# A change to a kernel

A Trainium2 kernel in Tile. Each change is traced through the code before it is run; then its result is given, and at the end why.

## The inputs

From the reference program:

~~~python
D_MODEL = 1024
BATCH = 1
SEQ = 2048
DEPTH = 1
CHUNK = 64
MEM_LEN = 256
FOX_HEADS = 8
FOX_HEAD_DIM = 64
FOX_WIDTH = FOX_HEADS * FOX_HEAD_DIM
POOL_WIDTH = D_MODEL - FOX_WIDTH
POOL_WINDOWS = (2, 4, 8, 16)
POOL_GROUPS = len(POOL_WINDOWS)
POOL_GROUP_DIM = POOL_WIDTH // POOL_GROUPS
IN_COLS = 3 * FOX_WIDTH + POOL_WIDTH + FOX_HEADS
MEM_HEADS = 4
MEM_HEAD_DIM = 128
MEM_WIDTH = MEM_HEADS * MEM_HEAD_DIM
D_FF = ((-(-8 * D_MODEL // 3) + 255) // 256) * 256
Q_BLOCK = 128
EPS = 1e-6
kernel_name = "fox_pool_hybrid_encoder"
_drawn_inputs = setup_inputs
def setup_inputs(seed: int = 0) -> dict:
    key = jax.random.key(seed)
    ks = jax.random.split(key, 24)
    f32 = jnp.float32
    D = D_MODEL
    def nrm(k, shape, fan_in):
        return jax.random.normal(k, shape, f32) * (fan_in ** -0.5)
    def gain(k, shape):
        return 1.0 + 0.05 * jax.random.normal(k, shape, f32)
    return {
        "x": jax.random.normal(ks[0], (BATCH, SEQ, D), f32),
        "mem": jax.random.normal(ks[1], (BATCH, MEM_LEN, D), f32),
        "g_mix": gain(ks[2], (DEPTH, D)),
        "w_in": nrm(ks[3], (DEPTH, D, IN_COLS), D),
        "b_forget": 3.0 + 0.5 * jax.random.normal(ks[4], (DEPTH, FOX_HEADS), f32),
        "g_q_fox": gain(ks[5], (DEPTH, FOX_HEAD_DIM)),
        "g_k_fox": gain(ks[6], (DEPTH, FOX_HEAD_DIM)),
        "w_pool": nrm(ks[7], (DEPTH, POOL_GROUPS, POOL_GROUP_DIM, POOL_GROUP_DIM), POOL_GROUP_DIM),
        "pool_scale": gain(ks[8], (DEPTH, POOL_WIDTH)),
        "w_out": nrm(ks[9], (DEPTH, D, D), D),
        "g_mem_q": gain(ks[10], (DEPTH, D)),
        "g_mem_kv": gain(ks[11], (DEPTH, D)),
        "w_mem_q": nrm(ks[12], (DEPTH, D, MEM_WIDTH), D),
        "w_mem_kv": nrm(ks[13], (DEPTH, D, 2 * MEM_WIDTH), D),
        "g_q_mem": gain(ks[14], (DEPTH, MEM_HEAD_DIM)),
        "g_k_mem": gain(ks[15], (DEPTH, MEM_HEAD_DIM)),
        "w_mem_out": nrm(ks[16], (DEPTH, MEM_WIDTH, D), MEM_WIDTH),
        "g_ffn": gain(ks[17], (DEPTH, D)),
        "w_gate_up": nrm(ks[18], (DEPTH, D, 2 * D_FF), D),
        "w_down": nrm(ks[19], (DEPTH, D_FF, D), D_FF),
    }
def setup_inputs(seed=0):
    import zlib
    import numpy as np
    out = dict(_drawn_inputs(seed))
    spreads = {}
    factors = {'g_q_fox': 6.075,
     'g_k_fox': 5.966,
     'g_mem_q': 8.0,
     'g_mem_kv': 8.0,
     'g_q_mem': 8.0,
     'g_k_mem': 8.0,
     'g_ffn': 8.0}
    for name, (base, spread) in spreads.items():
        noise = np.random.default_rng([zlib.crc32(name.encode()), seed]).standard_normal(out[name].shape)
        drawn = base * np.exp(spread * noise) if base else spread * noise
        out[name] = __import__('jax').numpy.asarray(drawn.astype(out[name].dtype))
    for name, factor in factors.items():
        out[name] = (out[name] * factor).astype(out[name].dtype)
    return out
~~~

## The kernel

This version passes the check below. Parts that the changes do not touch are left out, as marked.

~~~python
from contextlib import ExitStack
import concourse.bass as bass
import concourse.tile as tile
from concourse import mybir
from concourse.masks import make_identity
from concourse._compat import with_exitstack
F32 = mybir.dt.float32
F32R = mybir.dt.float32r
AF = mybir.ActivationFunctionType
ALU = mybir.AluOpType
AX = mybir.AxisListType
PSUM = bass.MemoryType.PSUM
DRAM = bass.MemoryType.DRAM
P = 128
S = 2048
D = 1024
KD = D // P
NT = S // P
# ... lines 19 to 25 left out
MW = MH * P
FF = 2816
NF = FF // P
# ... lines 29 to 33 left out
def block_kernel(ctx: ExitStack, tc: tile.TileContext, x, xT, memT, cols, rows, w_qkvf, w_p, w_pool, w_out,
                 w_mem_q, w_mem_kv, w_mem_out, w_gu, w_down, g_ffn_row, out):
    nc = tc.nc
    EN = mybir.EngineType
    in_order = lambda *more: tc.manual_schedule(engines={EN.PE, *more})
    act, dve, pool, pe, sp = nc.scalar, nc.vector, nc.gpsimd, nc.tensor, nc.sync
    def opened(stack, name, bufs=1, **kw):
# ... lines 41 to 43 left out
    def sub_hi(lo, src, hi, eng=None):
        (eng or dve).tensor_tensor(out=lo, in0=src, in1=f(hi), op=ALU.subtract)
    def mm3(ps, st, mv, first, last, goes_on=False):
        (sh, sl), (mh, ml) = st, mv
        pe.matmul(ps, lhsT=sh, rhs=mh, start=first, stop=False, skip_group_check=goes_on)
        pe.matmul(ps, lhsT=sh, rhs=ml, start=False, stop=False, skip_group_check=goes_on)
        pe.matmul(ps, lhsT=sl, rhs=mh, start=False, stop=last, skip_group_check=goes_on)
# ... lines 51 to 58 left out
    dr = opened(ctx, "dr", space=DRAM)
# ... lines 60 to 91 left out
    h2d = [dr.tile([P, D], F32, name=f"h2d{n}") for n in range(NT)]
    xTk = xT.rearrange("(k p) t -> p k t", p=P)
    B = 256
# ... lines 95 to 102 left out
    class Slots:
# ... lines 104 to 106 left out
        def take(self, dt):
            n = self.free.pop(0)
            return n, self.pl.tile(self.shape, dt, tag=f"{self.name}{n}", name=f"{self.name}{n}", bufs=1)
    xsl = Slots(xp, [P, 2, B], "xl", 9)
    xlow = []
    def x_load(b, src=xTk, qs=range(4)):
        while len(xlow) > 4:
            xsl.free.append(xlow.pop(0))
        tiles = []
# ... lines 116 to 120 left out
    def x_split(tiles, part=None, qs=range(4)):
        for q in qs:
# ... lines 123 to 130 left out
            m, lo = xsl.take(F32R)
# ... lines 132 to 140 left out
        act.activation(hi, raw, AF.Copy, scale=gain)
        dve.scalar_tensor_tensor(out=lo, in0=raw, scalar=gain, in1=f(hi), op0=ALU.mult, op1=ALU.subtract)
    def split(hi, lo, raw, gain=None, eng=None):
        if gain is None:
            act.copy(hi, raw)
            sub_hi(lo, raw, hi, eng)
        else:
            split_gain(hi, lo, raw, gain)
# ... lines 149 to 153 left out
    with ExitStack() as c0:
# ... lines 155 to 157 left out
        def token_sums(part):
            ssp = tpp.tile([P, 2], F32, tag="ss", name="ss", bufs=1)
            for j in range(2):
                for c in range(2):
                    pe.matmul(ssp[:, j:j + 1], lhsT=part[:, c, j * P:(j + 1) * P], rhs=ones[:, 0:1], start=c == 0,
# ... lines 163 to 170 left out
        first = in_order(EN.DVE, EN.Activation, EN.Pool, EN.SP)
        first.__enter__()
# ... lines 173 to 178 left out
        def load_kv(k):
            wk[k] = w_in_hi(k, F32)[:, :2 * MW]
            sp.dma_start(wk[k], w_mem_kv[k * P:(k + 1) * P, :])
        def split_kv(k):
            t_ = slab(k % 3, dt=F32R)
            hi, lo = t_[:, :2 * MW], t_[:, 2 * MW:]
            split(hi, lo, wk[k], g_mem_kv[:, k:k + 1])
            return hi, lo
        def load_w_in(k):
            n, raw = wsl.take(F32) if k < KD - 1 else (None, slab(3))
            w_raw[k] = n, raw[:, :QKVF]
            sp.dma_start(w_raw[k][1], w_qkvf[k * P:(k + 1) * P, :])
        def split_w_in(k):
            n, raw = w_raw[k]
            whi[k] = w_in_hi(k, F32R)
            wlo[k] = wsl.take(F32R)[1]
            split(whi[k][:], wlo[k][:], raw, g_mix[:, k:k + 1])
            wsl.free.append(n)
# ... lines 197 to 201 left out
        mpart = xp.tile([P, 2, B], F32, tag="part", name="part", bufs=1)
        mr = cst.tile([P, 2], F32, name="mr")
        for k in range(KD):
# ... lines 205 to 210 left out
            for m in range(2):
                ms_ = slice(m * P, (m + 1) * P)
                for a in range(2):
                    as_ = slice(a * MW, (a + 1) * MW)
                    mm3(kv[m][a][:], (mh[:, ms_], ml[:, ms_]), (wh[:, as_], wl[:, as_]), k == 0, k == KD - 1)
# ... lines 216 to 224 left out
            if k == 5:
                part = xp.tile([P, 2, B], F32, tag="part", name="part", bufs=1)
                x_split(xt, part[:])
# ... lines 228 to 232 left out
        mks, msk = ([zp.tile([P, MH, P], F32, tag="st", name="mks", bufs=4) for _ in range(2)] for _ in range(2))
# ... lines 234 to 236 left out
        for n in range(2, 4):
            sp.dma_start(mkvd[n], f(mkv[n]))
        kvs.close()
        def mem_key_norms():
            for m in range(2):
                act.activation(msk[m][:], mks[m][:], AF.Square)
                ms = zp.tile([P, MH], F32, tag="mkms", name="mkms", bufs=2)
                dve.tensor_reduce(out=ms[:], in_=msk[m][:], axis=AX.X, op=ALU.add)
# ... lines 245 to 248 left out
        def mem_keys():
            for m in range(2):
# ... lines 251 to 253 left out
                ms_ = slice(m * P, (m + 1) * P)
                split_gain(mkh[:, :, ms_], mkl[:, :, ms_], tp[:], gk_mem)
            for n in range(2):
                sp.dma_start(mkvd[n], f(mkv[n]))
        with ExitStack() as c1:
            zpp = opened(xstack, "zpp", space=PSUM)
            def project(i, j, hs, ls, ns, k_outer=False):
                zps = {n: zpp.tile([P, ZB], F32, tag="z", name="zps", bufs=4) for n in ns}
                ts = slice(j * P, (j + 1) * P)
                for k, n in ([(k, n) for k in range(KD) for n in ns] if k_outer else [(k, n) for n in ns for k in range(KD)]):
                    sl = slice(n * ZB, (n + 1) * ZB)
                    mm3(zps[n][:], (hs[k][:, ts], ls[k][:, ts]), (whi[k][:, sl], wlo[k][:, sl]), k == 0, k == KD - 1)
# ... lines 266 to 271 left out
            ssp = token_sums(part)
# ... lines 273 to 277 left out
            def normed_heads(i, z):
# ... lines 279 to 283 left out
                sp.dma_start(vd[:, :, i, :].rearrange("h p c -> p h c"), vq[:, :1024].rearrange("p (h c) -> p h c", h=H))
                dve.tensor_tensor(out=fl[:, :, i], in0=z[:, 1536:1544], in1=bfor, op=ALU.add)
# ... lines 286 to 289 left out
                dve.tensor_reduce(out=ms[:], in_=qf, axis=AX.X, op=ALU.add)
# ... lines 291 to 304 left out
            def to_heads(i, zr, qs):
                for q in qs:
# ... lines 307 to 312 left out
                    sp.dma_start(qkT[q][:, :, i * P:(i + 1) * P].rearrange("h p t -> p h t"), st[:])
            wp = opened(lstack, "wp")
            def project_p(hs, ls, zs, ks):
                per = NG // len(zs)
                for k, g in ([(k, g) for k in ks for g in range(NG)] if per == 1 else
                             [(k, g) for g in range(NG) for k in ks]):
                    mm3(zs[g // per][:, g % per], (wph[k][:, g * P:(g + 1) * P], wpl[k][:, g * P:(g + 1) * P]),
                        (hs[k], ls[k]), k == 0, k == KD - 1)
            def load_w_p(pl, k):
# ... lines 322 to 324 left out
                sp.dma_start(w_raw[k], w_p[k * P:(k + 1) * P, :])
            def split_w_p(k):
                split(wph[k][:], wpl[k][:], w_raw[k], g_mix[:, k:k + 1])
# ... lines 328 to 330 left out
            for b in range(NB):
                hs, ls = x_parts(xt)
                for j in range(2):
# ... lines 334 to 340 left out
                    else:
# ... lines 342 to 346 left out
                        if j == 0:
                            ssp = token_sums(part)
                        zps.update(project(i, j, hs, ls, range(1, 4)))
# ... lines 350 to 356 left out
                    if j == 0:
                        if b + 1 < NB:
                            part = xp.tile([P, 2, B], F32, tag="part", name="part", bufs=1)
                            x_split(xt, part[:])
# ... lines 361 to 365 left out
            zs = [zpp.tile([P, 2, B], F32, tag="z", name="zp", bufs=4) for _ in range(NG)]
            to_heads(NT - 2, zr, (3,))
# ... lines 368 to 377 left out
            to_heads(NT - 1, zr, range(4))
            first.__exit__(None, None, None)
    cdr = cd[:].rearrange("(h i) t -> h (i t)", h=H)
    def load_values(h):
        v = hp.tile([P, NT, P], F32R, tag="v", name="v", bufs=2)
        sp.dma_start(f(v[:]), vd[h])
        return v
    def load_head(h, pl, queue=sp):
# ... lines 386 to 393 left out
    with xstack:
        wq_ = opened(xstack, "wo_pool", side="right")
        pt = opened(xstack, "pt", side="right")
        def load_split(pl, src, name, eng=None):
            hi = pl.tile([P, 512], F32R, name=name + "h")
            lo = pl.tile([P, 512], F32R, name=name + "l")
            raw = zp.tile([P, 4, P], F32, tag="st", name="wr", bufs=4)
            sp.dma_start(raw[:] if len(src.shape) == 3 else raw[:].rearrange("p a c -> p (a c)"), src)
            split(hi[:], lo[:], raw[:].rearrange("p a c -> p (a c)"), eng=eng)
            return hi, lo
# ... lines 404 to 415 left out
        def windows(b, zs, rb, prev):
            pT = pt.tile([P, NG, HIS + B], F32, tag="pT", name="pT", bufs=2)
            if prev is None:
                pool.memset(pT[:, :, :HIS], 0.0)
            else:
                dve.tensor_copy(pT[:, :, :HIS], prev[:, :, B:B + HIS])
            per = NG // len(zs)
            for i, z in enumerate(zs):
# ... lines 424 to 427 left out
            for st in range(NG):
# ... lines 429 to 431 left out
                dve.tensor_tensor(out=nx[:, st:, lead:], in0=cur[:, st:, lead:],
                                   in1=cur[:, st:, lead - sh:HIS + B - sh], op=ALU.add)
                dve.scalar_tensor_tensor(out=mixed[:, st], in0=nx[:, st, HIS:], scalar=1.0 / (2 * sh),
                                         in1=pT[:, st, HIS:], op0=ALU.mult, op1=ALU.subtract)
                if b == 0:
                    dve.tensor_tensor(out=mixed[:, st, :HIS], in0=nx[:, st, HIS:2 * HIS], in1=pinv[:, st],
                                      op=ALU.mult)
                    dve.tensor_tensor(out=mixed[:, st, :HIS], in0=mixed[:, st, :HIS], in1=pT[:, st, HIS:2 * HIS],
                                      op=ALU.subtract)
# ... lines 441 to 446 left out
        def pooled(mxh, mxl):
            poh = pt.tile([P, NG, B], F32R, tag="poh", name="poh")
            pol = pt.tile([P, NG, B], F32R, tag="pol", name="pol")
            for i in range(2):
                op = zpp.tile([P, 2, B], F32, tag="z", name="op", bufs=4)
                for j in range(2):
                    g = 2 * i + j
                    mm3(op[:, j], (wph2[:, g], wpl2[:, g]), (mxh[:, g], mxl[:, g]), True, True)
# ... lines 455 to 458 left out
        def out_pool(b, poh, pol):
            for j in range(2):
                i = 2 * b + j
                ts = slice(j * P, (j + 1) * P)
                xr = pt.tile([P, D], F32, tag="xr", name="xr", bufs=4)
                sp.dma_start(xr[:], x[i * P:(i + 1) * P, :])
                for a in range(2):
                    ps = tpp.tile([P, 512], F32, tag="tp", name="oo", bufs=3)
                    for g in range(NG):
                        mm3(ps[:], (poh[:, g, ts], pol[:, g, ts]), (wop[g, a][0][:], wop[g, a][1][:]),
                            g == 0, g == NG - 1)
                    as_ = slice(a * 512, (a + 1) * 512)
                    dve.tensor_tensor(out=xr[:, as_], in0=ps[:], in1=xr[:, as_], op=ALU.add)
                pool.dma_start(h1d[i][:], xr[:])
        def cumulated():
            HN = H * NT
# ... lines 475 to 480 left out
            dve.scalar_tensor_tensor(out=e[:], in0=mn[:], scalar=2.0, in1=flv, op0=ALU.mult, op1=ALU.subtract)
            act.activation(e[:], e[:], AF.Exp)
            act.activation(e[:], e[:], AF.Ln, bias=ones[:, 0:1], scale=1.0)
            dve.tensor_tensor(out=e[:], in0=mn[:], in1=e[:], op=ALU.subtract)
            tots = pt.tile([P, H, NT], F32, name="tots")
            car = pt.tile([P, H, NT], F32, name="car")
# ... lines 487 to 490 left out
            for i in range(1, NT):
                pool.tensor_tensor(out=car[:, :, i:i + 1], in0=car[:, :, i - 1:i], in1=tots[:, :, i - 1:i], op=ALU.add)
            yield
            loc = tpp.tile([P, HN], F32, tag="ss", name="loc", bufs=1)
            pe.matmul(loc[:], lhsT=utri[:], rhs=e[:], start=True, stop=True)
            dve.tensor_tensor(out=e[:], in0=loc[:], in1=car[:].rearrange("p h i -> p (h i)"), op=ALU.add)
            yield
# ... lines 498 to 500 left out
            sp.dma_start(cd[:], mn[:])
            yield
        with in_order():
            prev, mxs, pos, cum = None, {}, {}, cumulated()
            for n in range(NB + 2):
                if n < NB:
# ... lines 507 to 509 left out
                    else:
                        zs = [zpp.tile([P, 2, B], F32, tag="z", name="zp", bufs=4) for _ in range(2)]
# ... lines 512 to 523 left out
                    if 1 <= n <= 3:
                        next(cum)
                    prev, *mxs[n] = windows(n, zs, rb, prev)
                if n == 5:
                    head0 = load_head(0, hpa)
                if n == NB:
                    lstack.close()
                    hp = opened(hps, "hp")
                    v0 = load_values(0)
                if n - 2 >= 0:
                    out_pool(n - 2, *pos.pop(n - 2))
                if 0 <= n - 1 < NB:
                    pos[n - 1] = pooled(*mxs.pop(n - 1))
# ... lines 537 to 545 left out
    def load_cat(i):
        c = hp.tile([P, NT, P], F32R, tag="v", name="v", bufs=2)
        cats[i] = c[:, :NG], c[:, NG:2 * NG], f(c[:, 2 * NG:3 * NG])
        sp.dma_start(cats[i][2], catT[i // 4][:, i % 4 * P:(i % 4 + 1) * P].rearrange("(k p) t -> p k t", p=P))
    def split_cat(i):
        hi, lo, raw = cats[i]
        dve.tensor_copy(hi, raw)
        sub_hi(lo, raw, hi)
    with ExitStack() as c0:
# ... lines 555 to 560 left out
        def later(n, fn):
            due.append([n, fn])
# ... lines 563 to 568 left out
        def score_items(unit):
# ... lines 570 to 574 left out
            for q in range(4):
# ... lines 576 to 578 left out
                unit["rows"].append(s)
                cm = hp.tile([P, 512], F32, tag="cm", name="cm", bufs=3)
                w_ = (q + 1) * P
                pool.affine_select(out=cm[:, :w_], in_=cb[:, 512 * b:512 * b + w_], pattern=[[-1, w_]],
                                   compare_op=ALU.is_ge, fill=BIG, base=q * P, channel_multiplier=1)
                mx = tpool.tile([P, 5], F32, tag="mx", name="mx", bufs=8)
                for c in range(b + 1):
                    w = min(512, n - 512 * c)
                    wn = max(256, w)
                    cs = slice(512 * c, 512 * c + w)
                    ps = sps.tile([P, 512], F32, tag="s", name="sps", bufs=3)
                    for a, kk in enumerate((kh, kl)):
                        pe.matmul(ps[:, :wn], lhsT=qs[:, i * P:(i + 1) * P], rhs=kk[:, 512 * c:512 * c + wn],
                                  start=(a == 0), stop=(a == 1))
                    dve.tensor_tensor_reduce(out=s[:, cs], in0=ps[:, :w], in1=(cm[:, :w] if c == b else cb[:, cs]),
                                             scale=1.0, scalar=BIG, op0=ALU.add, op1=ALU.min, accum_out=mx[:, c:c + 1])
                    if c == b:
                        ng = mx[:, 4:5] if b else mx[:, 0:1]
                        if b:
                            later(3, lambda mx=mx, ng=ng: dve.tensor_reduce(out=ng, in_=mx[:, :b + 1], axis=AX.X,
                                                                             op=ALU.min))
                        def expo(s=s, l=l, q=q, ng=ng, n=n, g=0):
                            w2 = min(1024, n - 1024 * g)
                            sl = slice(1024 * g, 1024 * g + w2)
# ... lines 603 to 606 left out
                    yield True
            later(EX + X2 + INV, lambda: inverse(unit))
        def inverse(unit):
# ... lines 610 to 612 left out
            pool.tensor_tensor(out=li[:], in0=l[:, :, 0], in1=l[:, :, 1], op=ALU.add)
            dve.reciprocal(li[:], li[:])
            sp.dma_start(ld[4 * h + b].rearrange("q t -> t q"), li[:])
            later(BACK, lambda: inverse_back(unit))
        def inverse_back(unit):
            h, b = unit["u"]
            unit["lb"] = lbs = tpool.tile([DH, 512], F32, tag="lbs", name="lbs", bufs=3)
            sp.dma_start(lbs[:], ld[4 * h + b].rearrange("q t -> (q t)").partition_broadcast(DH))
        def finish(unit, acc):
# ... lines 622 to 624 left out
            dve.tensor_tensor(out=fo[:], in0=acc[:DH, :], in1=fo[:], op=ALU.add)
# ... lines 626 to 631 left out
        def value_items(unit):
# ... lines 633 to 637 left out
            state = dict(n=0)
# ... lines 639 to 643 left out
            def step(flush=False):
# ... lines 645 to 649 left out
            for j in range(nk):
# ... lines 651 to 660 left out
                sl = slice(q0 * P, 512)
# ... lines 662 to 672 left out
                wait.append([lag, (j, qa, ph, pl)])
                step()
                yield True
            def drain():
                step(True)
# ... lines 678 to 680 left out
        units = [dict(u=(h, b)) for h in range(H) for b in range(NT // 4)]
# ... lines 682 to 685 left out
        def load_w_of():
            parts = halves(hpa)
            for n, (hi, lo) in enumerate(parts):
                wof[n // 2, n % 2] = hi, lo
                def load(n=n, hi=hi, lo=lo):
                    g, a = n // 2, n % 2
                    raw = spool.tile([P, 512], F32, tag="s0", name="wofr", bufs=4)
                    sp.dma_start(raw[:], w_out[g * P:(g + 1) * P, a * 512:(a + 1) * 512])
                    later(14, lambda: split(hi, lo, raw[:], eng=pool))
                later(4 + 4 * n, load)
        def load_w_q():
            parts = halves(hpb)
            for c in range(4):
                raw = spool.tile([P, 1024], F32, tag="s1", name="wqr", bufs=4)
                sp.dma_start(raw[:].rearrange("p (k c) -> p k c", k=2),
                             w_mem_q[c * 2 * P:(c + 1) * 2 * P, :].rearrange("(k p) c -> p k c", p=P))
                for n in range(2 * c, 2 * c + 2):
                    wq[n] = hi, lo = parts[n]
                    job = lambda hi=hi, lo=lo, n=n, v=raw[:, n % 2 * 512:(n % 2 + 1) * 512]: \
                          split(hi, lo, v, g_mem_q[:, n:n + 1])
                    if n < 2:
                        later(8 + 2 * n, job)
                    else:
                        rest.append(job)
        def all_scores():
            for un in units:
# ... lines 712 to 717 left out
                yield from score_items(un)
# ... lines 719 to 721 left out
        def all_values():
            for un in units:
                yield from value_items(un)
        with in_order(EN.DVE, EN.Activation):
            sg, vg = all_scores(), all_values()
            lead, more = 0, True
            while True:
                if more and lead < LEAD:
                    n = next(sg, None)
                    more = n is not None
                    lead += more
                else:
                    n = next(vg, None)
                    if n is None:
                        break
                    lead -= 1
                tick()
            while due:
                tick()
    def turn(bank, src, n, hi, lo, gain=None):
        for q in range(0, n, 4):
            tp = bank()
            for e_ in range(4):
                pe.transpose(tp[:, e_], src[:, q + e_], ident[:])
            if gain is None:
                act.copy(hi(q), tp[:])
                sub_hi(lo(q), tp[:], hi(q))
            else:
                act.activation(hi(q), tp[:], AF.Copy, scale=gain)
                dve.scalar_tensor_tensor(out=lo(q), in0=tp[:], scalar=gain, in1=f(hi(q)), op0=ALU.mult,
                                         op1=ALU.subtract)
    FT = 512
# ... lines 754 to 759 stand in the diff
        n = SLABS.index(op)
        hi, lo = (slab(2 * (n % 2) + c, (hpa, hpb)[n // 2], F32R) for c in range(2))
        ops[op] = [(hi[:, j * FT:(j + 1) * FT], lo[:, j * FT:(j + 1) * FT]) for j in range(4)]
    def token_ops(ps_, j, raw, sums, names, eng=dve):
        x = dict(zip(("x11", "x12", "x21", "x22"), raw))
        for n, nm in enumerate(("x11", "x12", "x21", "x22")):
            sp.dma_start(x[nm], hTd[2 * ps_ + n // 2][j + 4 * (n % 2)])
        tt = lambda o, p_, q_, op, e_=dve: e_.tensor_tensor(out=o, in0=p_, in1=q_, op=op)
        put = lambda nm, v: split(*ops[nm][j], v) if nm in names else None
        put("x11", x["x11"])
        put("x12", x["x12"])
        s1, s2 = sums
        tt(s1, x["x21"], x["x22"], ALU.add)
        tt(s2, s1, x["x11"], ALU.subtract)
        put("s2", s2)
        put("s1", s1)
        put("x22", x["x22"])
        tt(x["x21"], x["x11"], x["x21"], ALU.subtract, eng)
        tt(x["x12"], x["x12"], s2, ALU.subtract, eng)
        for nm, v in (("s3", x["x21"]), ("s4", x["x12"])):
            if nm in names:
                put(nm, v)
            else:
                pool.dma_start(late_d[nm][j][:], v)
    LATE = 4
    def turn_normed(i, q, hn, tp):
        for e_ in range(4):
            pe.transpose(tp[:, e_], hn[:, e_ * P:(e_ + 1) * P], ident[:])
        st = hp.tile([P, 4, P], F32, tag="cm", name="hst", bufs=3)
        dve.tensor_tensor(out=st[:], in0=tp[:], in1=gffn[:, q:q + 4].unsqueeze(2).to_broadcast([P, 4, P]), op=ALU.mult)
        pool.dma_start(hTd[i // 4][q:q + 4, :, i % 4 * P:(i % 4 + 1) * P].rearrange("k p t -> p k t"), st[:])
    def raw_in_v(j):
        v = hp.tile([P, 4, FT], F32, tag="v", name="xraw", bufs=2)
        return [v[:, n] for n in range(4)], [hp.tile([P, FT], F32, tag="cm", name="xsum", bufs=3)[:] for _ in range(2)]
    with ExitStack() as c0:
# ... lines 795 to 799 left out
        def h1t(i):
            h1 = tk.tile([P, D], F32, tag="h1", name="h1", bufs=6)
            sp.dma_start(h1[:], h1d[i][:])
            return h1
        h1s = {}
        def load_tile(i):
            h1s[i] = h1t(i)
            for c in (i, i + 1):
                if c < NT and c not in cats:
                    load_cat(c)
                    split_cat(c)
        def out_fox(i, a):
            h1, (hi, lo, _) = h1s[i], cats[i]
            ps = bigp.tile([P, 512], F32, tag="mm", name="mmps", bufs=2)
            for g in range(NG):
                mm3(ps[:], (hi[:, g], lo[:, g]), wof[g, a], g == 0, g == NG - 1)
            as_ = slice(a * 512, (a + 1) * 512)
            dve.tensor_tensor(out=h1[:, as_], in0=ps[:], in1=h1[:, as_], op=ALU.add)
        def transposed(src, n, hi, lo, gain=None):
            turn(lambda: bigp.tile([P, 4, P], F32, tag="tp", name="tp2", bufs=2), src, n, hi, lo, gain)
# ... lines 820 to 830 left out
        def query_norm(r, hTh, hTl):
            ps = bigp.tile([P, 512], F32, tag="mm", name="mmps", bufs=2)
            for k in range(KD):
                mm3(ps[:], (hTh[:, k], hTl[:, k]), wq[k], k == 0, k == KD - 1)
            mq = hp.tile([P, MH, P], F32, tag="cm", name="mq", bufs=3)
            act.activation(mq[:].rearrange("p h d -> p (h d)"), ps[:], AF.Copy, scale=r[:])
            sq = hp.tile([P, MH, P], F32, tag="cm", name="mqsq", bufs=3)
            act.activation(sq[:], mq[:], AF.Square)
            ms4 = tk.tile([P, MH], F32, tag="ms4", name="ms4", bufs=2)
            dve.tensor_reduce(out=ms4[:], in_=sq[:], axis=AX.X, op=ALU.add)
# ... lines 841 to 849 left out
        def softmax(mqh, mql):
            sc = bigp.tile([P, MH, MEM], F32, tag="sc", name="scps", bufs=1)
            for h in range(MH):
                mm3(sc[:, h], (mqh[:, h], mql[:, h]), (mkh[:, h], mkl[:, h]), True, True)
            ng = tk.tile([P, MH], F32, tag="ng4", name="ng4", bufs=2)
            dve.tensor_reduce(out=ng[:], in_=sc[:], axis=AX.X, op=ALU.max, negate=True)
# ... lines 856 to 862 left out
        def weights_tm(pm, pTh, pTl, j):
            ts = slice(j * P, (j + 1) * P)
            transposed(pm[:].rearrange("p h (m t) -> p (h m) t", m=2), 2 * MH,
                       lambda q: pTh[:].rearrange("p h m t -> p (h m) t")[:, q:q + 4, ts],
                       lambda q: pTl[:].rearrange("p h m t -> p (h m) t")[:, q:q + 4, ts])
        def mem_values(pTh, pTl):
            moh = tk.tile([P, MH, B], F32R, tag="moh", name="moh", bufs=1)
            mol = tk.tile([P, MH, B], F32R, tag="mol", name="mol", bufs=1)
            for h2 in range(2):
                mo = bigp.tile([P, 2, B], F32, tag="mo", name="mops", bufs=2)
                for e_ in range(2):
                    h = 2 * h2 + e_
                    hs_ = slice(h * P, (h + 1) * P)
                    for m in range(2):
                        mm3(mo[:, e_], (mvh[:, m, hs_], mvl[:, m, hs_]), (pTh[:, h, m], pTl[:, h, m]), m == 0, m == 1)
# ... lines 878 to 880 left out
        def mem_out(i, h1, mo, a):
            ts = slice((i % 2) * P, (i % 2 + 1) * P)
            as_ = slice(a * 512, (a + 1) * 512)
            ps = bigp.tile([P, 512], F32, tag="mm", name="mmps", bufs=2)
            for k in range(MH):
                mm3(ps[:], (mo[0][:, k, ts], mo[1][:, k, ts]), (wm[k, a][0][:], wm[k, a][1][:]),
                    k == 0, k == MH - 1)
            dve.tensor_tensor(out=h1[:, as_], in0=ps[:], in1=h1[:, as_], op=ALU.add)
            if a == 1:
                pool.dma_start(h2d[i][:], h1[:])
                if i >= NT - LATE:
# ... lines 892 to 900 left out
        def ffn_turn(i):
            hn = hns.pop(i)
            for q in range(0, KD, 4):
                turn_normed(i, q, hn[:, q * P:(q + 4) * P], bigp.tile([P, 4, P], F32, tag="tp", name="tp2", bufs=2))
        with in_order(EN.SP):
            qd, mqd, qtd, pmd, pts, mod = {}, {}, {}, {}, {}, {}
            for n in range(2):
# ... lines 908 to 910 left out
                if n == 0:
                    for job in rest:
                        job()
# ... lines 914 to 918 left out
            for n in range(NT + 1):
                if n < NT:
                    mqd[n] = query_norm(*qd.pop(n))
                if n - 5 in hns and n < NT:
# ... lines 923 to 925 left out
                if i < NT and i not in h1s:
# ... lines 927 to 930 left out
                if n < 2:
                    for e_ in range(2 * n, 2 * n + 2):
                        sp.dma_start(f(mkv[e_][:]), mkvd[e_])
                elif n < 4:
                    for h in range(2 * n - 4, 2 * n - 2):
                        for a in range(2):
                            wm[h, a] = hi, lo = [w4.tile([P, 512], F32R, name=f"wm{h}{a}{c}") for c in "hl"]
                            raw = hp.tile([P, 512], F32, tag="cm", name="wmr", bufs=3)
                            sp.dma_start(raw[:], w_mem_out[h * P:(h + 1) * P, a * 512:(a + 1) * 512])
                            split(hi[:], lo[:], raw[:])
                i = n - 3
                if i % 2 == 1 and 0 <= i < NT:
                    mod[i // 2] = mem_values(*pts.pop(i // 2))
                i = n - 1
                if 0 <= i < NT:
                    pmd[i] = softmax(*qtd.pop(i))
                i = n - 2
                if 0 <= i < NT:
                    if i % 2 == 0:
                        pts[i // 2] = [tk.tile([P, MH, 2, B], F32R, tag=t, name=t, bufs=1) for t in ("pTh", "pTl")]
                    weights_tm(pmd.pop(i), *pts[i // 2], i % 2)
                i = n - 4
                if ahead:
                    out_fox(n + 2, 0)
                elif i < NT:
                    mem_out(i, h1s[i], mod[i // 2], 0)
                if n + 1 < NT:
                    qd[n + 1] = query(h1s[n + 1])
                if ahead:
                    out_fox(n + 2, 1)
                elif i < NT:
                    mem_out(i, h1s.pop(i), mod[i // 2], 1)
                if n < NT:
                    qtd[n] = query_t(mqd.pop(n))
                if n == NT - 1:
                    for op in SLABS:
                        slab_op(op)
                for j in range(max(0, 2 * (n - NT + 1)), 2 * (n - NT + 2)):
                    token_ops(0, j, *raw_in_v(j), SLABS, pool)
            out_mem = lambda i, a: mem_out(i, h1s[i], mod[i // 2], a)
            out_mem(NT - 3, 0)
            weights_tm(pmd.pop(NT - 1), *pts[NT // 2 - 1], 1)
            out_mem(NT - 3, 1)
            ffn_turn(NT - 5)
            mod[NT // 2 - 1] = mem_values(*pts.pop(NT // 2 - 1))
            for i in range(NT - 2, NT):
                for a in range(2):
                    out_mem(i, a)
# ... lines 979 to 986 stand in the diff
            for op in OPS[4:]:
                ops[op] = [tuple(fb.tile([P, FT], F32R, tag=f"{op}{c}{j}", name=f"{op}{c}{j}", bufs=1)[:]
                                 for c in "hl") for j in range(4)]
        def put_late(op):
            for j in range(4):
                raw = temp("xr")
                sp.dma_start(raw, hTd[1][j + 4] if op == "x22" else late_d[op][j][:])
                split(*ops[op][j], raw)
        def late_tile(i):
            halves = [temp("h2") for _ in range(2)]
            ms = fb.tile([P, 2], F32, tag="fms", name="fms", bufs=2)
            for a, hv in enumerate(halves):
                sp.dma_start(hv, h2d[i][:, a * FT:(a + 1) * FT])
                act.activation(bank(6 + a), hv, AF.Square, scale=1.0 / 32.0, accum_out=ms[:, a:a + 1])
            pool.tensor_tensor(out=ms[:, 0:1], in0=ms[:, 0:1], in1=ms[:, 1:2], op=ALU.add)
            r = fb.tile([P, 1], F32, tag="fr", name="fr", bufs=2)
            rsqrt(r[:], ms[:, 0:1])
            for hv in halves:
                act.activation(hv, hv, AF.Copy, scale=r[:])
            def turns_():
                for a, hv in enumerate(halves):
                    turn_normed(i, 4 * a, hv, bank(6 + a).rearrange("p (k t) -> p k t", k=4))
            return turns_
        def raw_in_t(j):
            return [temp("xr") for _ in range(4)], [hp.tile([P, FT], F32, tag="cm", name="xsum", bufs=3)[:]
                                                    for _ in range(2)]
        def weight_ops(t):
            raw = hp.tile([P, KD, 2, P], F32, tag="v", name="graw", bufs=2)
            sp.dma_start(raw[:], w_gu[t].rearrange("p (k a c) -> p k a c", k=KD, a=2))
            b = {(kh, a): raw[:, 4 * kh:4 * kh + 4, a] for kh in range(2) for a in range(2)}
            quad = lambda v: v.rearrange("p (k c) -> p k c", k=4)
            sum_ = lambda n: quad(hp.tile([P, FT], F32, tag="cm", name=n, bufs=3)[:])
            w = {}
            def put(nm, v):
                w[nm] = hi, lo = word(), word()
                split(quad(hi), quad(lo), v)
            sub = lambda o, p_, q_: dve.tensor_tensor(out=o, in0=p_, in1=q_, op=ALU.subtract)
            put("b11", b[0, 0])
            put("b21", b[1, 0])
            t1 = sum_("t1")
            sub(t1, b[0, 1], b[0, 0])
            t2 = sum_("t2")
            sub(t2, b[1, 1], t1)
            put("t2", t2)
# ... lines 1031 to 1076 stand in the diff
                    act.copy(cur["s2"], a)
                    product(b, w["t1"], "s1", True)
                    product(a, w["t3"], "s3", False)
                    cur["s3"] = temp("s3")
# ... lines 1081 to 1136 stand in the diff
    col = lambda v, n: v.reshape(n, P).T
    pinv = np.zeros((NG, 16), np.float32)
    for g in range(NG):
        w = 2 << g
        pinv[g] = np.float32(1.0) / np.minimum(np.arange(16) + 1, w).astype(np.float32)
    w_in = a["w_in"][0]
    gu = a["w_gate_up"][0].reshape(KD, P, 2, NF, P)
    wd = a["w_down"][0]
    cols = [col(a["g_mix"][0], 8), col(a["g_mem_q"][0], 8), col(a["g_mem_kv"][0], 8),
            col(a["pool_scale"][0], 4), col(a["g_q_mem"][0], 1), col(a["g_k_mem"][0], 1), np.zeros((P, 2), np.float32)]
    rows = [a["g_q_fox"][0], a["g_k_fox"][0], a["b_forget"][0], pinv.reshape(-1)]
    arr = {
        "x": a["x"][0], "xT": a["x"][0].T, "memT": a["mem"][0].T,
        "cols": np.concatenate(cols, axis=1), "rows": np.concatenate(rows),
        "w_qkvf": np.concatenate([w_in[:, :3 * FOXW], w_in[:, 3 * FOXW + POOLW:]], axis=1),
        "w_p": w_in[:, 3 * FOXW:3 * FOXW + POOLW],
        "w_pool": a["w_pool"][0], "w_out": a["w_out"][0], "w_mem_q": a["w_mem_q"][0],
        "w_mem_kv": a["w_mem_kv"][0], "w_mem_out": a["w_mem_out"][0],
        "w_gu": gu.transpose(3, 1, 0, 2, 4).reshape(NF, P, KD * 2 * P),
        "w_down": wd.reshape(FF, 2, 512).transpose(1, 0, 2),
        "g_ffn_row": a["g_ffn"][0],
    }
    return {k: np.ascontiguousarray(v) for k, v in arr.items()}
def kernel(**inputs):
    import concourse.bacc as _bacc
    from concourse.bass_utils import run_bass_kernel_spmd as _run
    nc = _bacc.Bacc("TRN2", target_bir_lowering=False, num_devices=1)
    arrays, args = {}, []
    for name, a in _laid_out(inputs).items():
        arrays[f"in_{name}_dram"] = a
        args.append(nc.dram_tensor(f"in_{name}_dram", a.shape, mybir.dt.from_np(a.dtype), kind="ExternalInput").ap())
    args.append(nc.dram_tensor("out_0_dram", (S, D), F32, kind="ExternalOutput").ap())
# ... lines 1169 to 1172 left out
~~~

## The check

Each version is built for the chip and then run in the instruction-level simulator with its race detector on. The run must end, and the outputs must be finite and agree with the reference within bounds. A version can fail by a data race, a semaphore race, a deadlock, NaN or inf, wrong values, a read of memory that it has not written, or a refusal by the build. The simulator fills memory that was never written with NaN and refuses most reads of bytes that still belong to an earlier tile. Tile gives a tile its slot at its first write; tiles of one tag take their slots in the order in which the code first writes them, while other ready work may be reordered; a deadlock over slots is found when the kernel is built.

## Change 1, to the kernel above

~~~diff
--- before.py
+++ after.py
@@ -754,6 +754,10 @@
     hTd = [dr.tile([KD, P, FT], F32, name=f"hTd{n}") for n in range(S // FT)]
     actd = [[dr.tile([P, FT], F32, name=f"act{t}b{n}") for n in range(S // FT)] for t in range(NF)]
     SLABS = ("x11", "x12", "s2", "s1")
+    NK = NF // 2
+    wsum = [{f"t{n}": dr.tile([P, FT], F32, name=f"wt{n}k{k}") for n in range(1, 5)} for k in range(NK)]
+    act_sum = [[{f"s{n}": dr.tile([P, FT], F32, name=f"as{n}k{k}p{p_}") for n in range(1, 5)} for k in range(NK)]
+               for p_ in range(2)]
     late_d = {op: [dr.tile([P, FT], F32, name=f"{op}d{j}") for j in range(4)] for op in ("s3", "s4")}
     ops = {}
     def slab_op(op):
@@ -979,8 +983,8 @@
     with hps, ExitStack() as c0:
         fb = opened(c0, "ffb")
         fps = opened(c0, "fps", space=PSUM)
-        word = lambda: fb.tile([P, FT], F32R, tag="w", name="fw", bufs=28)[:]
-        temp = lambda n: fb.tile([P, FT], F32, tag="t", name=n, bufs=7)[:]
+        word = lambda: fb.tile([P, FT], F32R, tag="w", name="fw", bufs=16)[:]
+        temp = lambda n: fb.tile([P, FT], F32, tag="t", name=n, bufs=14)[:]
         bank = lambda n: fps.tile([P, FT], F32, tag=f"bk{n}", name=f"bk{n}", bufs=1)[:]
         OPS = ("x11", "x12", "s2", "s1", "s3", "s4", "x22")
         def late_ops():
@@ -1031,46 +1035,79 @@
             put("t1", t1)
             sub(b[0, 1], b[1, 1], b[0, 1])
             put("t3", b[0, 1])
-            put("b22", b[1, 1])
             t4 = sum_("t4")
             sub(t4, b[1, 0], t2)
             put("t4", t4)
+            put("b22", b[1, 1])
             return w
+        def down_sums(k):
+            raw = fb.tile([P, 4, FT], F32, tag="wd", name="wdr", bufs=1)
+            for c in range(2):
+                sp.dma_start(raw[:, 2 * c:2 * c + 2],
+                             w_down[:, (2 * k + c) * P:(2 * k + c + 1) * P, :].rearrange("a p c -> p a c"))
+            b11, b12, b21, b22 = (raw[:, n] for n in range(4))
+            sub = lambda o, p_, q_: pool.tensor_tensor(out=o, in0=p_, in1=q_, op=ALU.subtract)
+            t3 = temp("t3")
+            sub(t3, b22, b12)
+            sub(b12, b12, b11)
+            sub(b22, b22, b12)
+            sub(b21, b21, b22)
+            for nm, v in (("t3", t3), ("t1", b12), ("t2", b22), ("t4", b21)):
+                pool.dma_start(wsum[k][nm][:], v)
+        def act_sums(ps_, k, blocks, names):
+            to = lambda nm: act_sum[ps_][k][nm]
+            for nm in names:
+                p_, q_, op = dict(s3=("a11", "a21", ALU.subtract), s1=("a21", "a22", ALU.add),
+                                  s2=("s1", "a11", ALU.subtract), s4=("a12", "s2", ALU.subtract))[nm]
+                blocks[nm] = temp(nm)
+                pool.tensor_tensor(out=blocks[nm], in0=blocks[p_], in1=blocks[q_], op=op)
+                pool.dma_start(to(nm)[:], blocks[nm])
         def product(ps, wop, xop, first):
             for j in range(4):
                 cs = slice(j * P, (j + 1) * P)
                 mm3(ps, (wop[0][:, cs], wop[1][:, cs]), ops_now[xop][j], first and j == 0, j == 3, not first)
-        def gate_up(ps_, between):
+        def gate_up(ps_, between, follow, turned=0):
             prev = None
+            blocks = {}
             for t in range(NF + 1):
                 cur = None
                 if t < NF:
-                    if (t, 0) in between:
-                        between[t, 0]()
+                    for job in between.get((t, 0), ()):
+                        job()
                     w = weight_ops(t)
-                    if (t, 1) in between:
-                        between[t, 1]()
-                    a, b, c = (bank(3 * (t % 2) + n) for n in range(3))
+                    for job in between.get((t, 1), ()):
+                        job()
+                    a, b, c = (bank(3 * ((t + turned) % 2) + n) for n in range(3))
                     cur = dict(t=t, w=w, a=a, b=b)
                     product(a, w["b11"], "x11", True)
                     s1 = temp("s1")
                     act.copy(s1, a)
+                else:
+                    next(follow)
                 if prev:
+                    k, odd = divmod(prev["t"], 2)
                     product(prev["a"], prev["w"]["t4"], "x22", False)
                     g1 = temp("g1")
                     act.activation(g1, prev["a"], AF.Silu)
                     dve.tensor_tensor(out=prev["s3"], in0=prev["s3"], in1=g1, op=ALU.mult)
+                    blocks["a22" if odd else "a21"] = prev["s3"]
                     pool.dma_start(actd[prev["t"]][2 * ps_ + 1][:], prev["s3"])
+                    if odd:
+                        act_sums(ps_, k, blocks, ("s1", "s2"))
                 if cur:
                     product(c, w["b21"], "x12", True)
                     dve.tensor_tensor(out=s1, in0=c, in1=s1, op=ALU.add)
                     act.activation(s1, s1, AF.Silu)
                     cur["s1"] = s1
+                else:
+                    next(follow)
                 if prev:
                     product(prev["b"], prev["w"]["b22"], "s4", False)
                     dve.tensor_tensor(out=prev["s2"], in0=prev["b"], in1=prev["s2"], op=ALU.add)
                     dve.tensor_tensor(out=prev["s2"], in0=prev["s2"], in1=prev["s1"], op=ALU.mult)
+                    blocks["a12" if odd else "a11"] = prev["s2"]
                     pool.dma_start(actd[prev["t"]][2 * ps_][:], prev["s2"])
+                    act_sums(ps_, k, blocks, ("s4",) if odd else ("s3",))
                 if cur:
                     product(a, w["t2"], "s2", False)
                     cur["s2"] = temp("s2")
@@ -1081,56 +1118,89 @@
                     act.copy(cur["s3"], a)
                     dve.tensor_tensor(out=cur["s3"], in0=b, in1=cur["s3"], op=ALU.add)
                 prev = cur
-        def down(n, between):
-            ps = [bank(m) for m in range(8)]
-            ws, os_ = {}, {}
-            def part(t, j, a):
-                xh, xl, w = ws[t]
-                ts = slice(j * P, (j + 1) * P)
-                mm3(ps[2 * j + a], (xh[:, ts], xl[:, ts]), w[a], t == 0, t == NF - 1)
-            for t in range(NF):
-                if t in between:
-                    between[t]()
-                raw = hp.tile([P, 4, FT], F32, tag="v", name="draw", bufs=2)
-                sp.dma_start(raw[:, :2], w_down[:, t * P:(t + 1) * P, :].rearrange("a p c -> p a c"))
-                sp.dma_start(raw[:, 2], actd[t][n][:])
-                tiles = [(word(), word()) for _ in range(3)]
-                for (hi, lo), m in zip(tiles, (2, 0, 1)):
-                    split(hi, lo, raw[:, m])
-                ws[t] = (*tiles[0], tiles[1:])
-                if t < NF - TAIL:
-                    for j in range(4):
-                        for a in range(2):
-                            part(t, j, a)
-            for j in range(4):
-                i = 4 * n + j
-                for a in range(2):
-                    as_ = slice(a * 512, (a + 1) * 512)
+        def down(ps_, between):
+            X, Y = (0, 1, 2, 6), (3, 4, 5, 7)
+            wd = lambda a, odd: lambda k: w_down[a, (2 * k + odd) * P:(2 * k + odd + 1) * P, :]
+            ad = lambda half, odd: lambda k: actd[2 * k + odd][2 * ps_ + half][:]
+            ws = lambda nm: lambda k: wsum[k][nm][:]
+            as_ = lambda nm: lambda k: act_sum[ps_][k][nm][:]
+            products = ((ad(0, 0), wd(0, 0), X, True, "11"), (ad(0, 1), wd(0, 1), Y, True, "11"),
+                        (as_("s2"), ws("t2"), X, False, "12"), (as_("s1"), ws("t1"), Y, True, "22"),
+                        (as_("s3"), ws("t3"), X, False, "22"), (as_("s4"), wd(1, 1), Y, False, "12"),
+                        (ad(1, 1), ws("t4"), X, False, "21"))
+            outs = {}
+            step, raw = 0, None
+            for n, (xs, wsrc, banks, begins, to) in enumerate(products):
+                ps = [bank(m) for m in banks] if begins else held[banks]
+                if begins:
+                    held = {**(held if n else {}), banks: ps}
+                last = n == len(products) - 1
+                place = lambda j: (slice((4 * (2 * ps_ + int(to[0]) - 1) + j) * P, (4 * (2 * ps_ + int(to[0]) - 1) + j + 1) * P),
+                                   slice((int(to[1]) - 1) * FT, int(to[1]) * FT))
+                def part(j, k, x, w):
+                    mm3(ps[j], (x[0][:, j * P:(j + 1) * P], x[1][:, j * P:(j + 1) * P]), w,
+                        begins and k == 0, k == NK - 1, not begins)
+                def residual(j):
                     o = temp("o")
-                    sp.dma_start(o, h2d[i][:, as_])
-                    for t in range(NF - TAIL, NF):
-                        part(t, j, a)
-                    dve.tensor_tensor(out=o, in0=ps[2 * j + a], in1=o, op=ALU.add)
-                    pool.dma_start(out[i * P:(i + 1) * P, as_], o)
+                    rows_, cs = place(j)
+                    sp.dma_start(o, h2d[rows_.start // P][:, cs])
+                    return o
+                def take(j, fresh):
+                    o = outs[to][j]
+                    dve.tensor_tensor(out=o, in0=ps[j], in1=o, op=ALU.add)
+                    if not fresh or to == "21":
+                        rows_, cs = place(j)
+                        pool.dma_start(out[rows_, cs], o)
+                fresh = to not in outs
+                kept = {}
+                for k in range(NK):
+                    for job in between.get(step, ()):
+                        job()
+                    if step % 2 == 0:
+                        raw = hp.tile([P, 4, FT], F32, tag="v", name="draw", bufs=2)
+                    m = 2 * (step % 2)
+                    x, w = (word(), word()), (word(), word())
+                    sp.dma_start(raw[:, m], xs(k))
+                    sp.dma_start(raw[:, m + 1], wsrc(k))
+                    split(*x, raw[:, m])
+                    split(*w, raw[:, m + 1])
+                    if fresh and k == NK - 3:
+                        outs[to] = [residual(j) for j in range(4)]
+                    if last and k >= NK - TAIL:
+                        kept[k] = x, w
+                    else:
+                        for j in range(4):
+                            part(j, k, x, w)
+                    step += 1
+                    if not last or k < NK - 1:
+                        yield
+                for j in range(4):
+                    for k, (x, w) in kept.items():
+                        part(j, k, x, w)
+                    take(j, fresh)
+            yield
         TAIL = 3
         with in_order(EN.SP):
             late_ops()
             turns = {}
-            first = {(0, 1): lambda: (put_late("s3"), put_late("x22")), (1, 1): lambda: put_late("s4")}
+            early = {(0, 1): [lambda: (put_late("s3"), put_late("x22"))], (1, 1): [lambda: put_late("s4")]}
             for n in range(LATE):
-                first[4 + 2 * n, 1] = lambda n=n: turns.update({n: late_tile(NT - LATE + n)})
-                first[5 + 2 * n, 1] = lambda n=n: turns.pop(n)()
+                early[4 + 2 * n, 1] = [lambda n=n: turns.update({n: late_tile(NT - LATE + n)})]
+                early[5 + 2 * n, 1] = [lambda n=n: turns.pop(n)()]
+            for k in range(NK):
+                early.setdefault((2 * k + 1, 0), []).append(lambda k=k: down_sums(k))
+            def next_ops(j):
+                if j == 0:
+                    for op in SLABS:
+                        slab_op(op)
+                    late_ops()
+                token_ops(1, j, *raw_in_t(j), OPS)
             for ps_ in range(2):
                 ops_now = dict(ops)
-                gate_up(ps_, first if ps_ == 0 else {})
-                def next_ops(j):
-                    if j == 0:
-                        for op in SLABS:
-                            slab_op(op)
-                        late_ops()
-                    token_ops(1, j, *raw_in_t(j), OPS)
-                down(2 * ps_, {})
-                down(2 * ps_ + 1, {3 + 4 * j: (lambda j=j: next_ops(j)) for j in range(4)} if ps_ == 0 else {})
+                after = down(ps_, {20 + 14 * j: [lambda j=j: next_ops(j)] for j in range(4)} if ps_ == 0 else {})
+                gate_up(ps_, early if ps_ == 0 else {}, after, ps_)
+                for _ in after:
+                    pass
 def _laid_out(inp):
     import numpy as np
     a = {k: np.asarray(v) for k, v in inp.items()}
~~~

### Trace

1. The hunks in order.
 - Hunk 1 adds DRAM tiles `wsum[k]["t1".."t4"]` and `act_sum[p_][k]["s1".."s4"]`, k = 0..10, each [128, 512] F32.
 - Hunk 2 changes tag `w` from 28 to 16 buffers and tag `t` from 7 to 14.
 - Hunk 3 moves `put("b22", …)` after `t4` in `weight_ops`. It adds `down_sums` (tag `wd`, 1 buffer, pool ops) and `act_sums` (tag `t`, pool ops, DRAM writes). `gate_up` gains lists in `between`, `follow`, `turned` and `blocks`.
 - Hunk 4 rewrites `down` as a generator over seven products with bank sets X = (0,1,2,6) and Y = (3,4,5,7). The driver starts it inside `gate_up`.

2. Space. `w` falls by 12 × 2 KiB = 24 KiB, `t` grows by 7 × 2 KiB = 14 KiB, and `wd` is 4 × 512 × 4 = 8 KiB. The net is 2 KiB smaller. DRAM grows by 44 + 88 = 132 tiles of 256 KiB, about 33 MiB, against gigabytes.

3. Does the product algebra hold? In `down_sums`, raw index 2c+a, with c the row half and a the column half, so the order should be b11 = (c0,a0), b12 = (c0,a1), b21, b22. This matches the unpacking. t3 = b22−b12; t1 = b12−b11; t2 = b22−t1; t4 = b21−t2, stored as `b21−b22`. Activations: s1 = a21+a22, s2 = s1−a11, s3 = a11−a21, s4 = a12−s2. Winograd: p1 = a11b11, p2 = a12b21, p3 = s4b22, p4 = a22t4', p5 = s1t1, p6 = s2t2, p7 = s3t3, with t4' = t2−b21. Then c11 = p1+p2; c12 = p1+p6+p5+p3; c21 = p1+p6+p7−p4; c22 = p1+p6+p7+p5. The code's t4 = b21−t2 carries the sign, so a22·t4 adds.

4. Do the seven products put these sums in place? X starts with a11b11 and Y continues to 11. `ad(0,0)` reads `actd[2k][2ps_]`, which is a11; `ad(0,1)` is `actd[2k+1][2ps_]`, a12. In `gate_up`, `prev["s2"]` goes to index 2ps_, labelled a11 for even t and a12 for odd t; `prev["s3"]` goes to 2ps_+1, a21 or a22. `wd(0,1)` is w_down column half 0, odd rows: b21. Thus Y = p2. X then takes s2·t2, giving p1+p6. Y is restarted with s1·t1 = p5. X adds p7, giving p1+p6+p7. Y adds a12-type `s4`·b22 (`wd(1,1)`). X adds a22·t4.

5. Do the outputs collect them? Destinations: product 0 to "11" fresh, o = h2+X; not written. Product 1 "11": +Y, written: p1+p2. Product 2 to "12" fresh: residual+p1+p6. Product 3 to "22" fresh: residual+p5. Product 4 to "22": +p1+p6+p7, written. Product 5 to "12": Y = p5+p3, written. Product 6 to "21", fresh and forced written. All four agree. `place` uses row block 2ps_+to[0]−1, column half to[1]−1, as needed.

6. Is `held` right? X (0,1,2,6) set at n=0; at n=1, `held = {**held, Y: …}`. n=2 reads held[X]; n=3 re-begins Y; n=4 X, n=5 Y, n=6 X. At n=0 the generator evaluates `{**(held if n else {}), …}` without reading the unbound name. Generator locals survive the yields. `part`'s `ps` and `begins` are closures read during the same product.

7. Accumulation after a read: product 2 adds onto X with start=False after `take` read the bank. The bank's bits stay set, because no other first matmul hits bank 0,1,2,6 in between: X's tiles remain the live holders. The PSUM page states that a synchronised mid-group read is allowed, and `skip_group_check=not begins` covers the check. Product 0 ends with stop at k = NK−1, also for later products.

8. PSUM bank collision with `gate_up`. With `turned=0`, t = 21 uses `bank(3·1+n)` = 3,4,5; t = 20 used 0,1,2. At t = 22 `follow` is advanced twice before the last `prev` products. The generator's first advance runs product 0 on X: banks 0,1,2,6, freed by t = 20, whose last reads (`cur["s3"]` from a and b, c's s1 add, t4, b22 for t=20) were issued during t = 21. prev (t=21) still uses a = 3 and b = 4. No overlap. For `ps_ = 1`, `turned = 1` puts t = 21 in `(21+1)%2 = 0`, banks 0,1,2. Then `follow` takes X, 0,1,2,6, while `prev["a"]` = bank 0 and `prev["b"]` = bank 1 are still to be used!

9. Does that hold for `turned=1`? t = 21: `3 * (22 % 2)` = 0. So a = bank 0, b = 1, c = 2. At t = 22 the else branch executes `next(follow)`, whose `bank(0)` takes a new tile of tag bk0 with one buffer. Its first write is the matmul of product 0. 10. Question: can that write be served before the old tile is finished? The t = 21 tile of bk0 is still accessed later in code by `product(prev["a"], prev["w"]["t4"], "x22", False)`, by `act.activation(g1, prev["a"], AF.Silu)`, and bk1 by `product(prev["b"], …, "s4", False)`. The slot is released only after every accessor, and PE is one of the engines issued in code order under `in_order(EN.SP)`. So product 0's first matmul into bank 0 waits for the old tile's release, while the old tile's t4 matmul stands behind it on the same queue. `part(0, 0, …)` is really issued at that first `next`: n = 0 is not `last`, so k = 0 is not deferred to `kept`. X is a constant in `down` and does not follow `ps_`. The cycle stands.

11. Does the first pass meet it earlier? For `ps_ = 0` the t = 21 banks are 3,4,5 and the two advances touch 0,1,2,6; the remaining reads of 3 and 4 finish before Y starts at product 1, eleven steps later. The end of `down(0)` is on X, and `turned = 1` starts pass 1 at 3,4,5, whose last Y reader is product 5. The turn helps the start of pass 1; 22 trips, an even number, make its end land on 0,1,2.

12. Tag `t` in pass 0. Blocks a11, a12, a21, a22 and s1..s4 for one pair plus g1 and current s1, s2, s3 rotate through 14 buffers. Order in trip 2k+2, where `prev` is the odd t = 2k+1: s1(2k+2), g1, s1, s2 sums, s2, s4, s3. The longest-held is a21, allocated as s3 at even t. From there to the `act_sums` s1 read in the next pair step come, in order: s1, g1, the s3 sum of k, s2, s3, then s1, g1, sums; under 14. In `down`, outs "12" and "22" hold 8 while `next_ops` takes 4 `xr`: 12. These close.

13. Tag `w`: each t takes 7 words, and b22 and t4 are used one trip later. With 16, t's seven coexist with the previous seven. At t = 22 the two follow steps take 8, reusing words of t = 20 and one beyond 14; the needed t = 21 words are not reclaimed before use (7 + 8 = 15). Moving b22 last matches its later use.

14. Legality of the new Pool work: `down_sums` and `act_sums` operands are SBUF tiles, the DMAs from Pool do not cast, and `wdr` is written by two SP DMAs before its reads. `wsum[k]` is written at t = 2k+1 of pass 0, before `down(0)` reads it. `act_sum` s3 and s4 are written before product 4 and 5.

15. Weighing. The algebra, destinations, DRAM traffic and the other pools close. The one fault met on every schedule is at t = 22 of pass 1: a one-buffer bank tag is asked to hold a new tile whose first PE write precedes, on the same ordered queue, the last uses of the tile it replaces. The forecast is that the slot cycle is found when the kernel is built, as a deadlock.

Verdict before the run: it deadlocks (chance of passing: 4 in 100).

### Result

The version deadlocked.

~~~text
DeadlockException: Deadlock detected!
Tile draw_24208 (needed by I-24213, InstDMACopy from kernel.py::1163) is waiting for a slot of tag 'v' of pool 'hp' (bufs=2); all of that tag's slots are held by draw_24118, draw_24163.
Tile bk0_24029 (needed by I-24044, InstMatmult from kernel.py::48) is waiting for a slot of tag 'bk0' (without tag= or offset=, a tile's tag is its name) of pool 'fps' (bufs=1); all of that tag's slots are held by bk0_23923.
Tile fw_24141 (needed by I-24147, InstTensorCopy from kernel.py::145) is waiting for a slot of tag 'w' of pool 'ffb' (bufs=16); all of that tag's slots are held by fw_23915, fw_23916, fw_23919, fw_23920, fw_24034, fw_24035, fw_24036, fw_24037, fw_24078, fw_24079, fw_24080, fw_24081, fw_24119, fw_24120, fw_24121, fw_24122.
If the tiles on a line above must be live at the same time, raise bufs= for their tag or give some of them another tag.
  line 1239, in kernel: with tile.TileContext(nc) as tc:
~~~

## Trying a fix

Steps 8 to 10 found it: `bk0_23923` is the bank of t = 21 in pass 1, and `bk0_24029` is product 0's bank in `X`, whose matmul precedes the old tile's last matmul on PE. The `fw` and `draw` lines follow. `X` must follow `turned`.

~~~diff
--- before.py
+++ after.py
@@ -1120,5 +1120,5 @@
                 prev = cur
         def down(ps_, between):
-            X, Y = (0, 1, 2, 6), (3, 4, 5, 7)
+            X, Y = ((0, 1, 2, 6), (3, 4, 5, 7))[::-1 if ps_ else 1]
             wd = lambda a, odd: lambda k: w_down[a, (2 * k + odd) * P:(2 * k + odd + 1) * P, :]
             ad = lambda half, odd: lambda k: actd[2 * k + odd][2 * ps_ + half][:]
~~~

In pass 1 product 0 now opens banks 3, 4, 5 and 7, which t = 20 and the first pass have finished with; banks 0, 1, 2 and 6 wait until product 1, after the last uses of t = 21. Pass 0 is unchanged and the slot counts stay equal. The remaining risk is a fault in the values or a race, because this version never reached the simulator; the recounted sums and destinations hold. Chance of passing: 88 in 100.

The patched version passed the check.

The run confirms that, with the bank sets exchanged in pass 1, the build orders the program and its values agree in the simulator; it was not run on a chip. The patch cures the fault for the check, adds no wait and gives up nothing. "`X` must follow `turned`" is too strong: calling `gate_up` with `turned` 0 in pass 1 would also put t = 21 on 3, 4, 5, by the code; no run tested that.

## Why change 1 failed

Deciding rule, from the message and code: an in-order queue cannot wait for a slot that only a later instruction on it frees. Before the change `down` was called after `gate_up` had returned, so on PE every matmul of `down` stood behind the last products of t = 21. In pass 0 the new order is harmless: t = 21 sits on 3, 4, 5.

On a chip. The build stops while the instructions are being ordered, so no program exists and nothing reaches a chip.

The trace in hindsight. Steps 8 to 11 decided it, and the message confirms both tile and tag.

Step 8: "c's s1 add" and the `cur["s3"]` copy "were issued during t = 21" is false; those are in trip 20, and only the t4 and b22 reads are in trip 21. "Advanced twice before the last `prev` products" is also inexact: the first `next(follow)` stands before the t4 product, the second between the t4 and b22 products.

Step 12: the "longest-held is a21" is a11, allocated one tile earlier and read by the later s2 sum; with `t3` and two `h2` its span reaches 14 tiles, and for k = 0, with `t3` and the four `xr` of `put_late("s4")`, it reaches 16. So "under 14" is false as a count of tiles; the patched version still passed with 14 buffers, because short-lived tiles such as `xr` and g1 give their slots back earlier. "s2, s4, s3" is s4, s2, s3.

Step 13: "takes 7 words" is 14, seven hi/lo pairs, so two trips' full sets (28) do not coexist in 16; "7 + 8 = 15" should be 4 held + 8 = 12.

To carry over. When a later phase is started inside the last trip of a loop that alternates PSUM banks, compute the last trip's banks for each pass and compare them with the first banks the new phase writes, given the in-order matmul queue.
